# A change to a kernel

A Trainium2 kernel in raw Bass. Each change is traced through the code before it is run; then its result is given, and at the end why.

## The inputs

From the reference program:

~~~python
D_MODEL = 1024
BATCH = 1
SEQ = 256
DEPTH = 2
GRID_W = 64
HEAD_DIM = 128
ATTN_WIDTH = D_MODEL
N_HEADS = ATTN_WIDTH // HEAD_DIM
N_KV_HEADS = 2
GROUP = N_HEADS // N_KV_HEADS
KV_WIDTH = N_KV_HEADS * HEAD_DIM
Q_BLOCK = 128
ROPE_THETA = 10000.0
ROPE_HALF = HEAD_DIM // 2
POOL_WINDOWS = (2, 4, 8, 16)
N_POOL_GROUPS = 4
POOL_WIDTH = D_MODEL // 2
POOL_GROUP_DIM = POOL_WIDTH // N_POOL_GROUPS
IN_COLS = ATTN_WIDTH + 2 * KV_WIDTH + POOL_WIDTH + 2 * D_MODEL
N_PEER_HEADS = 8
PEER_QUERY_DIM = 512
SUBKEY_DIM = PEER_QUERY_DIM // 2
N_KEYS = 128
N_EXPERTS = N_KEYS * N_KEYS
PEER_TOPK = 16
TOKEN_BLOCK = 128
N_ADA = 6
EPS = 1e-6
CTX_LEN = 256
N_HEADS_2 = 16
HEAD_DIM_2 = D_MODEL // N_HEADS_2
D_FF = 2816
N_MIXERS = 2
NA_KH_MAX = 8
NA_KW = 16
NA_QC = 16
NA_KBW = 2 * NA_KW
CONV_W = 3
ROPE_BASE = 10000.0
N_MOD = 9
N_NA_LAYERS = (DEPTH + N_MIXERS - 1) // N_MIXERS
N_CONV_LAYERS = DEPTH // N_MIXERS
DN_ALPHA = (2.0 * DEPTH) ** 0.25
LN_EPS = 1e-6
def setup_inputs(seed=0):
    out = dict(first_inputs(seed))
    for name, value in second_inputs(seed + 1).items():
        if name != "x":
            out[name + "_2"] = value
    return out
def setup_inputs(seed=0):
    import zlib
    import numpy as np
    out = dict(_drawn_inputs(seed))
    spreads = {}
    factors = {'ada_b': 3.935,
     'norm_mix_w': 3.745,
     'q_norm_w': 8.0,
     'k_norm_w': 8.0,
     'pool_scale': 4.09,
     'norm_ffn_w': 2.795,
     'ctx_2': 200.0,
     'ada_b_2': 4.44,
     'na_rpb_2': 64.0,
     'c_ctx_2': 8.0}
    for name, (base, spread) in spreads.items():
        noise = np.random.default_rng([zlib.crc32(name.encode()), seed]).standard_normal(out[name].shape)
        drawn = base * np.exp(spread * noise) if base else spread * noise
        out[name] = jnp.asarray(drawn.astype(out[name].dtype))
    for name, factor in factors.items():
        out[name] = (out[name] * factor).astype(out[name].dtype)
    return out
~~~

## The kernel

This version passes the check below. Parts that the changes do not touch are left out, as marked.

~~~python
from collections import namedtuple
import numpy as np
import concourse.bass as bass
from concourse import mybir
from concourse.alu_op_type import AluOpType as ALU
F32 = mybir.dt.float32
F32R = mybir.dt.float32r
U32 = mybir.dt.uint32
ACT = mybir.ActivationFunctionType
AX = mybir.AxisListType
P = 128
D = 1024
KT = D // P
T = 256
TT = T // P
DEPTH = 2
GRID_W = 64
EPS = 1e-6
HEADS, KV_HEADS, HEAD_DIM = 8, 2, 128
# ... lines 20 to 22 left out
ROW_UNITS = 12
# ... lines 24 to 26 left out
HEADS2, HEAD_DIM2 = 16, 64
# ... lines 28 to 73 left out
def plan():
# ... lines 75 to 102 left out
    add("na_o", KT, True)
# ... lines 104 to 130 left out
    for name, units, split, source, groups in rows:
        before = ROW_UNITS if name.startswith("w_in") else 0
        out[name] = Stage(name, units, split, source, place[name, 0], s, r, g - before)
# ... lines 134 to 146 left out
def operands_made():
# ... lines 148 to 151 left out
    order += [(name, KT) for name in ("ffn.0.0", "ffn.0.0.x", "kv_ctx", "qkv", "na_o", "ffn.0.1", "ffn.1.0", "conv_in",
# ... lines 153 to 158 left out
BOUNDARIES = ("na_o", "ffn.0.1", "ffn.1.0", "conv_o", "ffn.1.1")
NORM_OF = {"na_o": (0, 1), "ffn.0.1": (0, 2), "ffn.1.0": (1, 0), "conv_o": (1, 1), "ffn.1.1": (1, 2)}
def column_places():
    at, out = 0, {}
# ... lines 163 to 166 left out
TABLES = [("ident", P), ("iota", P), ("cos1", T), ("sin1", T), ("inv_count", POOL_GROUPS * T),
          ("cos2", T), ("sin2", T), ("cos2_q", T), ("sin2_q", T), ("swap2", P), ("mask", GRID_W)]
def table_places():
    at, out = 0, {}
# ... lines 171 to 182 left out
        self.at = {}
    def __call__(self, name, k=1):
        self.at[name] = self.at.get(name, 0) + k
        return self.at[name]
def build(nc, ctx, stream, columns, tables, x_in, ctx_in, rpb, c_rows, norm_rows, head_rows, h_spill, c_spill, gate_spill, out):
    stages, order, place, spans, folded_units, fold_at, _ = plan()
    fold_after = folds_after()
    made = operands_made()
# ... lines 191 to 194 left out
    def sem(name):
        return ctx.enter_context(nc.semaphore(name))
    X = sb("X", [P, KT, T])
    XHL = sb("XHL", [P, KT, 2, T], F32R)
    XH, XL = XHL[:, :, 0, :], XHL[:, :, 1, :]
# ... lines 200 to 214 left out
    c_rows_at = side[:, 0:2 * D]
    c_query = side[:, 0:D].rearrange("p (n w) -> p n w", w=D // 2)
# ... lines 217 to 222 left out
    ident = sb("ident", [P, P])
# ... lines 224 to 229 left out
        at = 72 * DEPTH if side else 72 * l
# ... lines 231 to 235 left out
    c_kept = sb("c_kept", [P, 2, D // 2])
    small = sb("small", [P, 64])
    UNREAD = 62
    XT = X[:, :, :].rearrange("p k t -> p (k t)").rearrange("p (n w) -> p n w", w=D)
# ... lines 240 to 243 left out
    def stat(at, n=1):
        return small[:, at:at + n]
    TOTAL, LOCAL, SPREAD, APART, BETWEEN, MEAN, VARIANCE, DEVIATION, INVERSE, OFFSET = (0, 4, 8, 12, 14, 16, 18, 20, 22, 24)
    banks = [ctx.enter_context(nc.psum_tensor(f"bank{i}", [P, 512], F32)) for i in range(8)]
    def A(at, n):
        return arena[:, at:at + n]
    def tiles(at, n, w=T):
# ... lines 251 to 254 left out
        at = col_at[name][0]
# ... lines 256 to 265 left out
    QUERY, SCORES, REPL, CAND, CREPL, EQ, PICK = 0, 8192, 12288, 14336, 16384, 18432, 20480
    VALS, IDXU, IDXF = 22528, 22784, 23040
    TOPV, TOPU, TOPA, TOPB, TMPU = 23296, 23424, 23552, 23680, 24192
    CHOICES = 24320
    CANDIDATES = 4 * TOPK + 4 * (TOPK - 4)
    DECODE, DECODED = 25088, 25088 + 5 * P
    CTX, BIAS, X2, TAB2, RMS2 = 0, 2048, 10240, 14336, 16128
# ... lines 273 to 278 stand in the diff
    GATED, SQUARED = 12288, 14336
    X2HL = in_arena("X2HL", [P, KT, 2, T], X2, F32R)
    first_pair = (XH, XL, XHL[:, :, :, :].rearrange("p k two t -> p k (two t)"))
    second_pair = (X2HL[:, :, 0, :], X2HL[:, :, 1, :], X2HL[:, :, :, :].rearrange("p k two t -> p k (two t)"))
    pool_pair = (in_arena("pool_h", [P, POOL_GROUPS, T], POOLX, F32R)[:, :, :],
                 in_arena("pool_l", [P, POOL_GROUPS, T], POOLX + POOL_GROUPS * T, F32R)[:, :, :])
    merged_pair = (in_arena("merged_h", [P, KT, T], MERGED, F32R)[:, :, :],
# ... lines 286 to 292 left out
    def heads_of(at, tt, keys=False):
        first = at + tt * TOKEN_HEADS
        return A(first + D, KV_HEADS * HEAD_DIM) if keys else A(first, D)
# ... lines 296 to 304 left out
    c_experts = tiles(SUMS + D, 2, D // 2)
    unread_experts, unread_ffn = tiles(SUMS, 2, D // 2), tiles(QT, 2, D // 2)
    token_sums = tiles(SUMS, TT, D)
# ... lines 308 to 313 left out
    def norm_row(n, which, half):
        at = NORM_ROWS[n] + D * which + HALF * half
# ... lines 316 to 342 left out
    xh_ready = sem("xh_ready")
    xl_ready = sem("xl_ready")
# ... lines 345 to 348 left out
    dve_step = sem("dve_step")
# ... lines 350 to 356 left out
    swapped = sem("swapped")
    roped = sem("roped")
    gates_sig = sem("gates_sig")
    scores_ready = sem("scores_ready")
    negmax_ready = sem("negmax_ready")
    exp_done = sem("exp_done")
    probs_ready = sem("probs_ready")
# ... lines 364 to 369 stand in the diff
    sum_turned = sem("sum_turned")
    route_scores = sem("route_scores")
    route_evacuated = sem("route_evacuated")
    top_shifted = sem("top_shifted")
    top_exp = sem("top_exp")
    choices_ready = sem("choices_ready")
# ... lines 376 to 432 left out
    def ctx_tile_at(j, late):
        k, rest = divmod(j - late - CTX_FROM, 3)
# ... lines 435 to 440 left out
    def _(sp):
# ... lines 442 to 454 left out
        sp.dma_start(c_kept[:, :, :], c_rows[0, :, :].rearrange("p (n w) -> p n w", w=D // 2)).then_inc(c_loaded, 16)
# ... lines 456 to 515 left out
    def _(pool):
        pool.dma_start(X[:, :, :], x_in).then_inc(x_loaded, 16)
        pool.dma_start(cols[:, :], columns).then_inc(prepared, 16)
        pool.dma_start(ident[:, :], tables[:, tab_at["ident"][0]:tab_at["ident"][0] + P]).then_inc(prepared, 16)
        pool.dma_start(iota[:, :], tables[:, tab_at["iota"][0]:tab_at["iota"][0] + P]).then_inc(prepared, 16)
        pool.memset(mean_d[:, :], 1.0 / D).then_inc(constants_set, 1)
# ... lines 522 to 525 left out
        for n in range(2):
            pool.dma_start(c_rows_at[:, n * D:(n + 1) * D], c_rows[1 + n, :, :]).then_inc(rows_loaded, 16)
        for l in range(DEPTH):
            if l:
                pool.wait_ge(xl_ready, made["w_in.1"])
                pool.dma_start(c_query, c_spill[0, :, :].rearrange("p (n w) -> p n w", w=D // 2))\
                    .then_inc(query_c_loaded, 16)
                pool.dma_start(c_experts, c_spill[0, :, :].rearrange("p (n w) -> p n w", w=D // 2))\
# ... lines 534 to 538 left out
            if l == 0:
                pool.wait_ge(c_ready, 2)
                for n in range(2):
                    pool.dma_start(c_spill[n, :, :], c_rows_at[:, n * D:(n + 1) * D]).then_inc(c_stored, 16)
                pool.wait_ge(c_stored, 32)
            else:
                pool.wait_ge(folded, folds_by("fold1.1", 47))
                pool.dma_start(c_kept[:, :, :], c_spill[1, :, :].rearrange("p (n w) -> p n w", w=D // 2))\
# ... lines 547 to 553 left out
        for k in range(KT):
            if k >= 2:
                pool.wait_ge(xl_ready, made["ffn.0.0"] - KT + k - 1)
            pool.dma_start(HS[:, k % 2, :], ctx_in[:, k, :]).then_inc(ctx_staged[k % 2], 16)
        pool.wait_ge(xl_ready, made["ffn.0.0"])
        pool.wait_ge(gate_done, KEYS * DEPTH)
        pool.dma_start(c_ffn, c_spill[0, :, :].rearrange("p (n w) -> p n w", w=D // 2)).then_inc(ffn_c_loaded, 16)
# ... lines 561 to 563 left out
        for qb in range(TT):
            for r2 in range(2):
                row = 2 * qb + r2
                dst = arena[64 * r2:64 * r2 + 64, BIAS + qb * HEADS2 * T:BIAS + (qb + 1) * HEADS2 * T]
                pool.dma_start(dst.rearrange("p (h r) -> p h r", h=HEADS2),
# ... lines 569 to 571 left out
        for n, name in enumerate(("ffn.0.0.x", "qkv")):
            pool.wait_ge(xl_ready, made[name])
# ... lines 574 to 580 left out
        def load_gate(n, name=None, units=(0, 0)):
# ... lines 582 to 584 left out
            for part, k in enumerate(units):
# ... lines 586 to 588 left out
                pool.dma_start(A(GATE_SPREAD, D)[:, at], gate_spill[n:n + 1, at].broadcast_to([P, HALF]))\
                    .then_inc(gate_loaded, 16)
        def load_norm(n, name, units):
            for part, k in enumerate(units):
                beside(name, k)
                which, quarter = divmod(part, 4)
                at = slice(T * quarter, T * (quarter + 1))
                pool.dma_start(A(NORM_ROWS[n] + D * which, D)[:, at],
# ... lines 597 to 609 left out
    def _(act):
# ... lines 611 to 613 left out
        def hi(st, k, i=0, per=0):
            s, q = st.s + k, place[st.name, k]
            for half in range(2):
# ... lines 617 to 620 left out
                act.activation(wh[:, n % 4, :], raw[:, q % 4, HALF * half:HALF * (half + 1)],
                               ACT.Copy).then_inc(hi_ready, 1)
# ... lines 623 to 654 left out
        def second_part(at):
            def evacuate(k, bank, released):
                act.activation(arena[:, bass.ds(at + k * T, T)], bank[:, T:2 * T], ACT.Copy).then_inc(parts_copied, 1)
            return evacuate
        def to_arena(at, func=ACT.Copy, scale=1.0):
# ... lines 660 to 663 left out
        def pairs(st, nin, func, hooks=None, then=None, opened=False):
# ... lines 665 to 673 left out
            def second_parts(j):
# ... lines 675 to 679 left out
                act.activation(AG[:, j % 2, :], banks[4 + (st.g + j) % 2][:, T:2 * T], ACT.Copy).then_inc(parts_copied, 1)
                group_done(st, j * per if j else 1)
                act.activation(AP_[:, j % 2, :], banks[6 + (st.g + j) % 2][:, T:2 * T], ACT.Copy).then_inc(parts_copied, 1)
# ... lines 683 to 719 left out
        def operand(ks, source, shift=None, pair=first_pair):
            for k in ks:
                act.wait_ge(m_ready, seen("m_ready"))
                if shift is None:
                    act.activation(pair[0][:, k, :], source[:, k, :], ACT.Copy).then_inc(xh_ready, 1)
                else:
                    act.activation(pair[0][:, k, :], source[:, k, :], ACT.Identity, bias=shift(k)).then_inc(xh_ready, 1)
# ... lines 727 to 734 left out
        def take_table(func):
            act.activation(small[:, UNREAD:UNREAD + 1], eps[:, 0:1], func)
        def token_root(bank, func, dst, updates=0):
# ... lines 738 to 741 left out
        def copy_sum(st):
            for half in range(2):
                sum_closed(act, st, half)
                act.activation(token_sums[:, 0, HALF * half:HALF * (half + 1)], banks[half][:, :],
                               ACT.Copy).then_inc(sum_copied[0], 1)
# ... lines 747 to 753 left out
        for l in range(DEPTH):
# ... lines 755 to 770 left out
            def normed_heads(tt, heads):
                for h in heads:
                    source = banks[6 + tt][:, (h - HEADS) * P:(h - HEADS + 1) * P] if h >= HEADS else \
                        banks[2 * tt + h // 4][:, (h % 4) * P:(h % 4 + 1) * P]
                    act.activation(A(PROJ + tt * TOKEN_HEADS + h * P, P), source, ACT.Copy,
# ... lines 776 to 788 left out
            for tt in range(TT):
                square_heads(tt, banks[6 + tt], D, KV_HEADS * HEAD_DIM)
            for tt in range(TT):
                act.activation(A(VN, 2 * T).rearrange("p (g n w) -> p g n w", g=KV_HEADS, w=P)[:, :, tt, :],
                               banks[6 + tt][:, T:2 * T].rearrange("p (g w) -> p g w", w=P),
                               ACT.Copy).then_inc(first_values, 1)
# ... lines 795 to 809 left out
            for c in range(5):
                act.wait_ge(head_turned, 5 * l + c + 1)
                act.activation(A(ROPED + 512 * c, 512), banks[TURN_BANKS[c]][:, :], ACT.Copy).then_inc(roped, 1)
# ... lines 813 to 819 left out
            def exps(h):
# ... lines 821 to 823 left out
                for qb in range(TT):
                    if hh >= 2:
                        act.wait_ge(transposed, hh - 1)
                    act.activation(A(PR + (h % 2) * 512 + qb * T, T), banks[HEAD_BANKS[h % 4]][:, qb * T:(qb + 1) * T],
                                   ACT.Exp, bias=small[:, o + 2 + qb:o + 3 + qb], scale=softmax_scale,
                                   accum_out=small[:, o + 4 + qb:o + 5 + qb]).then_inc(exp_done, 1)
# ... lines 830 to 835 left out
            for h in range(HEADS):
                hh = l * HEADS + h
                act.wait_ge(transposed, hh + 1)
                if hh >= 2:
                    act.wait_ge(pv_done, hh - 1)
                act.activation(A(PT + (h % 2) * 512, 512), banks[6 + h % 2][:, :], ACT.Copy).then_inc(pt_copied, 1)
                if h + 2 < HEADS:
                    exps(h + 2)
                act.wait_ge(pv_done, hh + 1)
                act.activation(XH[:, h, :], banks[2 + h % 2][:, 0:T], ACT.Copy).then_inc(xh_ready, 1)
# ... lines 846 to 860 left out
            for c in range(4):
                if c == 3:
                    hi(U, 0)
                for tt in range(TT):
# ... lines 865 to 868 left out
                    act.activation(A(SCORES + tt * LISTS * KEYS + c * 512, 512), banks[6 + tt][:, :],
                                   ACT.Copy).then_inc(route_evacuated, 1)
            def row_highs(j, i=0):
# ... lines 872 to 874 left out
                act.activation(AH[:, j % 2, :], AP_[:, j % 2, :], ACT.Copy).then_inc(row_high, 1)
            first = l * BATCHES
            for u in range(KEYS):
# ... lines 878 to 882 left out
                for b in batches_of(u):
                    act.wait_ge(unweighted_ready, first + b + 1)
                    act.wait_ge(onehots_free, first + b + 1)
                    for n in range(BATCH):
                        t = BATCH * b + n
                        last = act.activation(by_weight[:, b % 2, n * P:(n + 1) * P], unweighted[:, n * P:(n + 1) * P],
                                              ACT.Copy, scale=routed[:, 2, t:t + 1])
# ... lines 890 to 894 left out
                for b in batches_of(u - 2):
# ... lines 896 to 898 left out
                    act.activation(A(b * HOT, HOT), banks[b % 2][:, :], ACT.Copy).then_inc(gate_banks_free, 1)
# ... lines 900 to 910 left out
            for j in range(2 + unrolled // 4 * 4, KEYS):
# ... lines 912 to 914 left out
                if k is not None:
                    act.wait_ge(m_ready, seen("m_ready"))
                    act.activation(XH[:, k, :], HS[:, k % 2, :], ACT.Copy).then_inc(xh_ready, 1)
# ... lines 918 to 921 left out
        ctx_tiles, modul, rms = tiles(CTX, KT), tiles(TMP, KT), A(RMS2, T)
# ... lines 923 to 929 left out
        def order_gate(n):
            act.wait_ge(gate_loaded, 32 * (n + 1))
            act.activation(A(GATE_ROW, D).rearrange("p (k w) -> p k w", w=P),
                           A(GATE_SPREAD, D).rearrange("p (w k) -> p k w", k=KT), ACT.Copy).then_inc(gate_ready, 1)
        def token_statistics(n):
# ... lines 935 to 939 left out
            act.activation(stat(DEVIATION, TT), stat(VARIANCE, TT), ACT.Sqrt, bias=eps[:, 0:1],
                           scale=1.0 / D).then_inc(deviation_ready, 1)
        def boundary(n):
            token_statistics(n)
            act.wait_ge(inverse_ready, n + 1)
            part = XT[:, 0, T:D]
            act.activation(part, part, ACT.Identity, bias=stat(OFFSET), scale=stat(INVERSE)).then_inc(normed_first, 1)
            def round_tile(k):
# ... lines 948 to 951 left out
                act.activation(XH[:, k, :], modul[:, k, :], ACT.Copy).then_inc(xh_ready, 1)
# ... lines 953 to 973 left out
        def values(st, tokens):
            group_done(st, st.units - 1)
            for tt in range(TT):
                for half in range(2):
                    act.activation(A(VNAT + (tokens + tt) * D + HALF * half, HALF), banks[2 * tt + half][:, :],
                                   ACT.Copy).then_inc(v_ready, 1)
# ... lines 980 to 997 left out
        product(st, None, 16, 24, then=stages["na_o"])
        values(st, 0)
        before = DEPTH * HEADS
        def exps2(n):
            act.wait_ge(negmax_ready, before + n + 1)
            if n >= 2:
                act.wait_ge(transposed, before + 2 * (n - 2) + 2)
            o = 8 * (n % 4)
            for i in range(2):
                act.activation(A(PR2 + (n % 2) * 1024 + i * 512, 512), banks[PAIR_BANKS[n % 2] + i][:, :], ACT.Exp,
# ... lines 1008 to 1018 stand in the diff
                    act.wait_ge(pv_done, before + n - 1)
                act.activation(A(PT2 + (n % 2) * 1024 + i * 512, 512), banks[2 + i][:, :],
# ... lines 1021 to 1028 stand in the diff
        take_table(ACT.Sqrt)
        product(stages["na_o"], then=stages["ffn.0.1"], both=True)
        boundary(0)
        pairs(stages["ffn.0.1"], 2, ACT.Silu, {18: lambda: order_gate(1)}, then=stages["ffn.1.0"], opened=True)
        take_table(ACT.Sqrt)
        hi(stages["ffn.1.0"], 1)
        boundary(1)
        pairs(stages["ffn.1.0"], 2, ACT.Silu, {18: lambda: order_gate(2)}, then=stages["conv_in"], opened=True)
# ... lines 1037 to 1053 left out
    def _(dve):
        seen = Seen()
        steps = Steps()
        tt_op = dve.tensor_tensor
        MUL, ADD, SUB = ALU.mult, ALU.add, ALU.subtract
# ... lines 1059 to 1062 left out
        def lo(st, k, i=0, per=0):
            s, q = st.s + k, place[st.name, k]
            for half in range(2):
                n = 2 * s + half
                dve.wait_ge(hi_ready, n + 1 + 2 * per * i)
                tt_op(wl[:, n % 4, :], raw[:, q % 4, HALF * half:HALF * (half + 1)], wh[:, n % 4, :].bitcast(F32),
                      SUB).then_inc(lo_ready, 1)
            if (st.name, k) in fold_after:
                fold(st.name, *fold_after[st.name, k])
        def fold(host, name, n):
            q = place[name, n]
            if name == "fold2":
                l, at = divmod(n, 72)
# ... lines 1076 to 1084 left out
            unit = raw[:, q % 4, :].rearrange("p (n w) -> p n w", w=D // 2)
# ... lines 1086 to 1130 left out
        def pairs(st, nin, combine, hooks=None, then=None, opened=False):
# ... lines 1132 to 1148 left out
            def middle(j, i, body):
# ... lines 1150 to 1166 left out
                tt_op(AL[:, j % 2, :], AP_[:, j % 2, :], AH[:, j % 2, :].bitcast(F32), SUB).then_inc(act_ready, 1)
# ... lines 1168 to 1198 left out
        def rest(ks, source, shift=None, pair=first_pair):
            for k in ks:
                dve.wait_ge(xh_ready, seen("xh_ready"))
                high = pair[0][:, k, :].bitcast(F32)
                if shift is None:
                    tt_op(pair[1][:, k, :], source[:, k, :], high, SUB).then_inc(xl_ready, 1)
                else:
                    dve.scalar_tensor_tensor(pair[1][:, k, :], source[:, k, :], shift(k), high, ADD,
                                             SUB).then_inc(xl_ready, 1)
# ... lines 1208 to 1240 left out
        def stream_sum(st, factor, view, semaphore):
            for half in range(2):
                sum_closed(dve, st, half)
                dve.tensor_copy(token_sums[:, 1, HALF * half:HALF * (half + 1)], banks[2 + half][:, :])\
                   .then_inc(sum_copied[1], 1)
            for k in range(KT):
                if k % 2 == 0:
                    dve.wait_ge(sum_turned, seen("sum_turned"))
                dve.scalar_tensor_tensor(view[:, k, :], turned_sum(k), factor(k), view[:, k, :], MUL,
# ... lines 1250 to 1256 stand in the diff
            step(dve.tensor_scalar(coef[:, 0, :], modulation(l, base, 1, side), 1.0, None, ADD))
            settle()
            if bias is not None:
                step(tt_op(coef[:, 1, :], column(bias, 0, KT), coef[:, 0, :], MUL))
                settle()
                step(tt_op(coef[:, 1, :], coef[:, 1, :], modulation(l, base, 0, side), ADD))
# ... lines 1263 to 1270 left out
        for l in range(DEPTH):
# ... lines 1272 to 1402 left out
            tt_op(pm, pm, u, SUB).then_inc(pool_ready, 1)
# ... lines 1404 to 1414 left out
            def maxes(h):
# ... lines 1416 to 1418 left out
                step(dve.reduce_max(small[:, o:o + 2], banks[HEAD_BANKS[h % 4]][:, :].rearrange("p (q k) -> p q k", q=TT), AX.X))
                settle()
                dve.tensor_scalar(small[:, o + 2:o + 4], small[:, o:o + 2], -softmax_scale, None, MUL)\
                   .then_inc(negmax_ready, 1)
            def normalise(h):
                hh = l * HEADS + h
                o = (h % 4) * 8
                dve.wait_ge(exp_done, 2 * (hh + 1))
                step(dve.reciprocal(small[:, o + 6:o + 8], small[:, o + 4:o + 6]))
                settle()
                for qb in range(TT):
                    p = A(PR + (h % 2) * 512 + qb * T, T)
                    dve.tensor_scalar(p, p, small[:, o + 6 + qb:o + 7 + qb], None, MUL).then_inc(probs_ready, 1)
# ... lines 1432 to 1452 left out
            for h in range(HEADS):
# ... lines 1454 to 1457 left out
                dve.wait_ge(xh_ready, seen("xh_ready"))
                tt_op(XL[:, h, :], banks[2 + h % 2][:, 0:T], XH[:, h, :].bitcast(F32), SUB).then_inc(xl_ready, 1)
# ... lines 1460 to 1483 left out
            for tt in range(TT):
# ... lines 1485 to 1544 left out
                tt_op(tiles(RW, PEER_HEADS, TOPK), topv, topv[:, :, 0:1].broadcast_to([P, PEER_HEADS, TOPK]),
                      SUB).then_inc(top_shifted, 1)
# ... lines 1547 to 1585 left out
            for tt in range(TT):
                dve.wait_ge(top_exp, seen("top_exp"))
                w3 = tiles(CHOICES + 384 * tt + 256, PEER_HEADS, TOPK)
                step(dve.reduce_sum(small[:, 0:PEER_HEADS], w3, AX.X))
                settle()
                step(dve.reciprocal(small[:, 8:8 + PEER_HEADS], small[:, 0:PEER_HEADS]))
                settle()
                tt_op(w3, w3, small[:, 8:16].unsqueeze(2).broadcast_to([P, PEER_HEADS, TOPK]),
# ... lines 1594 to 1624 left out
            def row_lows(j, i=0):
# ... lines 1626 to 1628 left out
                tt_op(AL[:, j % 2, :], AP_[:, j % 2, :], AH[:, j % 2, :].bitcast(F32), SUB).then_inc(row_ready, 1)
# ... lines 1630 to 1650 left out
            for j in range(2 + unrolled // 4 * 4, KEYS):
# ... lines 1652 to 1662 left out
                if k is not None:
                    dve.wait_ge(xh_ready, seen("xh_ready"))
                    tt_op(XL[:, k, :], HS[:, k % 2, :], XH[:, k, :].bitcast(F32), SUB).then_inc(xl_ready, 1)
# ... lines 1666 to 1669 left out
        ctx_tiles, modul, rms = tiles(CTX, KT), tiles(TMP, KT), A(RMS2, T)
# ... lines 1671 to 1686 left out
        def centre(view, tile_wise=True):
            dve.wait_ge(stat_ready, seen("stat_ready"))
            for k in range(KT):
                tt_op(view[:, k, :], view[:, k, :], banks[6][:, 0:T], SUB).then_inc(centred, 1)
# ... lines 1691 to 1737 left out
        def masked(n):
            dve.wait_ge(bias_loaded, 16 * TT * 2)
            part = A(BIAS, TT * HEADS2 * T).rearrange("p (n c) -> p n c", c=GRID_W)[:, n * eighth:(n + 1) * eighth, :]
            step(tt_op(part, part, spread(mask, eighth), ADD))
        eighth = TT * HEADS2 * ROWS // 8
# ... lines 1743 to 1765 left out
        def rope2(at, cos, sin, c, n):
            x = tiles(at + 512 * c, 2)
            step(tt_op(tiles(TMP, 2), x, spread(cos, 2), MUL))
# ... lines 1769 to 1773 left out
            tt_op(x, x, tiles(TMP, 2), ADD).then_inc(roped, 1)
# ... lines 1775 to 1779 left out
        for c, (a, b) in enumerate(((18, 20), (20, 21), (21, 23), (23, 24))):
            rope2(KTL, cos2, sin2, c, 4 + c)
            update_view((4 + c,))
            product(st, None, a, b, then=stages["na_o"])
        before = DEPTH * HEADS
        def maxes2(n):
            t, qb = divmod(n, 2)
            o = 8 * (n % 4)
            for i in range(2):
                bank = banks[PAIR_BANKS[n % 2] + i]
                dve.wait_ge(scores_ready, before + 2 * n + i + 1)
                step(tt_op(bank[:, 0:T], bank[:, 0:T], A(BIAS + (qb * HEADS2 + 2 * t + i) * T, T), ADD))
            for i in range(2):
                dve.wait_ge(dve_step, steps.n - 1)
# ... lines 1794 to 1818 stand in the diff
            operand_coefficients(next_l, next_base, 0, f"ln_g.{l}.{which}", f"ln_b.{l}.{which}")
        def lo_half(st, k, half):
            n, q = 2 * (st.s + k) + half, place[st.name, k]
            dve.wait_ge(hi_ready, n + 1)
            tt_op(wl[:, n % 4, :], raw[:, q % 4, HALF * half:HALF * (half + 1)], wh[:, n % 4, :].bitcast(F32),
                  SUB).then_inc(lo_ready, 1)
        def token_sums_closed(st, n):
# ... lines 1826 to 1863 left out
            step(tt_op(stat(APART, TT), stat(LOCAL, TT), stat(LOCAL + TT, TT), SUB))
# ... lines 1865 to 1879 left out
        def boundary(st, n, then):
# ... lines 1881 to 1885 left out
            for tt, a, b in ((0, 0, T), (1, 0, T), (1, T, D)):
# ... lines 1887 to 1923 left out
        def ffn(name, l, which, n, then, after=None):
# ... lines 1925 to 1937 left out
        product(stages["na_o"], None, then=stages["ffn.0.1"])
        boundary(stages["na_o"], 0, stages["ffn.0.1"])
# ... lines 1940 to 2014 left out
    def _(pe):
# ... lines 2016 to 2025 left out
        def tile(st, k, i, per, out, pair):
            awaited = st.name in made and k == 0 and per == 0
            for half in range(2):
                n = 2 * (st.s + k) + half
                pe.wait_ge(lo_ready, n + 1 + 2 * per * i)
                for kk in range(4):
                    kt = 4 * half + kk
                    if awaited:
                        pe.wait_ge(xl_ready, made[st.name] - KT + kt + 1)
                    last = three(out, n, P * kk, P * (kk + 1), pair[0][:, kt, :], pair[1][:, kt, :], kt == 0,
                                 kt == KT - 1)
                last.then_inc(halves_free, 1)
        def merged_passes(out, n, a, b, pair, kt):
            high, both = pair[0][:, kt, :], pair[2][:, kt, :]
            if kt < KT - 1:
                pe.matmul(out, wh[:, n % 4, a:b], both, start=kt == 0, stop=False, skip_group_check=True)
# ... lines 2042 to 2051 left out
        def merged_opening(st, outs, pair):
            for half in range(2):
                pe.wait_ge(lo_ready, 2 * (st.s + 1) + half + 1)
                for kk in range(4):
                    kt = 4 * half + kk
                    pe.wait_ge(xl_ready, made[st.name] - KT + kt + 1)
                    for c in range(2):
                        last = merged_passes(outs[c], 2 * (st.s + c) + half, P * kk, P * (kk + 1), pair, kt)
                        if kk == 3 and (half or c == 0):
                            last.then_inc(halves_free, 1 + (half and c))
        def opening(st, outs, pair, shared):
            for half in range(2):
                pe.wait_ge(lo_ready, 2 * (st.s + 1) + half + 1)
                for kk in range(4):
                    kt = 4 * half + kk
                    pe.wait_ge(xl_ready, made[st.name] - KT + kt + 1)
                    for c in range(2):
                        last = three(outs[c], 2 * (st.s + c) + half, P * kk, P * (kk + 1), pair[0][:, kt, :],
                                     pair[1][:, kt, :], kt == 0 and not (shared and c), kt == KT - 1 and not
# ... lines 2071 to 2073 left out
        def product(st, a=0, b=None, pair=first_pair, opened=False, merged=False):
            b = st.units if b is None else b
            def one(k, i, per):
# ... lines 2077 to 2080 left out
                elif merged:
                    pe.wait_ge(xl_ready, made[st.name])
# ... lines 2083 to 2126 left out
        def query_rows(st):
            for k in range(KT):
                pe.wait_ge(xl_ready, made[st.name] - KT + k + 1)
# ... lines 2130 to 2138 left out
        def key_rows(st):
            for k in range(KT):
                n = 2 * (st.s + KT) + k
                pe.wait_ge(lo_ready, n + 1)
                for tt in range(TT):
# ... lines 2144 to 2146 left out
                    last = pe.matmul(out, XL[:, k, at], wh[:, n % 4, :], start=False, stop=k == KT - 1)
                last.then_inc(halves_free, 1)
        def value_rows(st, a, b, pair):
            for k in range(a, b):
                kt = k - (st.units - KT)
                for half in range(2):
                    n = 2 * (st.s + k) + half
                    pe.wait_ge(lo_ready, n + 1)
                    for tt in range(TT):
                        out, at = banks[2 * tt + half][:, :], slice(tt * P, (tt + 1) * P)
                        high, low = pair[0][:, kt, at], pair[1][:, kt, at]
                        pe.matmul(out, high, wh[:, n % 4, :], start=kt == 0, stop=False)
                        pe.matmul(out, high, wl[:, n % 4, :], start=False, stop=False)
                        last = pe.matmul(out, low, wh[:, n % 4, :], start=False, stop=kt == KT - 1)
# ... lines 2161 to 2208 left out
        def turn_sum():
            for half in range(2):
# ... lines 2211 to 2213 left out
                for o in range(4 * half, 4 * half + 4):
                    for tt in range(TT):
                        last = pe.transpose(turned_sum(o)[:, tt * P:(tt + 1) * P], token_sums[:, tt, o * P:(o + 1) * P],
                                            ident[:, :])
# ... lines 2218 to 2231 left out
        for l in range(DEPTH):
# ... lines 2233 to 2241 left out
            for c in range(5):
                for h in (2 * c, 2 * c + 1):
                    for tt in range(TT):
                        last = pe.transpose(banks[TURN_BANKS[c]][:, (h % 2) * T + tt * P:(h % 2) * T + (tt + 1) * P],
                                            A(ROT + tt * TOKEN_HEADS + h * P, P), ident[:, :])
# ... lines 2247 to 2257 left out
            def scores(h):
                for qb in range(TT):
                    last = pe.matmul(banks[HEAD_BANKS[h % 4]][:, qb * T:(qb + 1) * T], A(ROPED + h * T + qb * P, P),
                                     A(ROPED + (8 + h // 4) * T, T), start=True, stop=True)
                last.then_inc(scores_ready, 1)
            def begin_projection(kt):
                st = stages[f"attn_o.{l}"]
                n = 2 * st.s + kt // 4
                if kt == 0:
                    pe.wait_ge(exp_done, 2 * HEADS * l + 2 * (HEADS - 3))
                    pe.wait_ge(lo_ready, 2 * st.s + 2)
                for k in (kt, kt + 1):
                    pe.wait_ge(xl_ready, made[st.name] - HEADS + k + 1)
                    last = three(banks[4 + st.g % 2][:, 0:T], n, P * (k % 4), P * (k % 4 + 1), first_pair[0][:, k, :],
                                 first_pair[1][:, k, :], k == 0, k == KT - 1)
                if kt % 4 == 2:
                    last.then_inc(halves_free, 1)
            def turn_probs(h):
                hh = l * HEADS + h
                pe.wait_ge(probs_ready, 2 * (hh + 1))
                if h >= 2:
                    pe.wait_ge(pt_copied, hh - 1)
                for qb in range(TT):
                    for kt in range(TT):
                        last = pe.transpose(banks[6 + h % 2][:, kt * T + qb * P:kt * T + (qb + 1) * P],
                                            A(PR + (h % 2) * 512 + qb * T + kt * P, P), ident[:, :])
# ... lines 2284 to 2290 left out
            for k in range(POOL_GROUPS):
                pe.wait_ge(xl_ready, made[st.name] - POOL_GROUPS + k + 1)
# ... lines 2293 to 2296 left out
            for h in range(HEADS):
                hh = l * HEADS + h
                if h + 3 < HEADS:
                    if h:
                        pe.wait_ge(exp_done, 2 * hh)
# ... lines 2302 to 2307 left out
                if h >= 2:
                    pe.wait_ge(xl_ready, made[f"attn_o.{l}"] - HEADS + h - 1)
                else:
                    pe.wait_ge(pool_gated, 4 * l + 3 + h)
                for kt in range(TT):
                    last = pe.matmul(banks[2 + h % 2][:, 0:T], A(VN + (h // 4) * T + kt * P, P),
                                     A(PT + (h % 2) * 512 + kt * T, T), start=kt == 0, stop=kt == TT - 1)
                last.then_inc(pv_done, 1)
# ... lines 2316 to 2349 left out
            for u in range(KEYS):
# ... lines 2351 to 2354 left out
                if u == TURN_AT:
                    for tt in range(TT):
                        pe.wait_ge(choices_ready, seen("choices_ready"))
                        for n in range(3):
                            last = pe.transpose(banks[tt][:, n * P:(n + 1) * P], A(CHOICES + 384 * tt + n * P, P),
                                                ident[:, :])
# ... lines 2361 to 2415 left out
        before = DEPTH * HEADS
        def scores2(n):
            t, qb = divmod(n, 2)
            at = t * T
            for keys, k_at in enumerate((KTL, KTC)):
                for i in range(2):
                    part = slice(64 * i, 64 * i + 64)
                    if n >= 2 and keys == 0:
                        pe.wait_ge(exp_done, 2 * before + 2 * (n - 2) + i + 1)
                    last = pe.matmul(banks[PAIR_BANKS[n % 2] + i][:, keys * T:(keys + 1) * T],
                                     arena[part, QT + at + qb * P:QT + at + (qb + 1) * P],
                                     arena[part, k_at + at:k_at + at + T], start=True, stop=True)
                    if keys:
# ... lines 2429 to 2435 stand in the diff
                    last = pe.transpose(banks[2 + i][:, kt * P:(kt + 1) * P],
# ... lines 2437 to 2453 stand in the diff
        pe.wait_ge(roped, 5 * DEPTH + 8)
        pe.wait_ge(v_ready, 6)
        scores2(1)
        scores2(2)
        pe.wait_ge(v_ready, 8)
        turn_probs2(0)
        for n in range(HEADS2):
            if n + 3 < HEADS2:
                scores2(n + 3)
# ... lines 2463 to 2468 stand in the diff
                for half in range(2):
                    n = 2 * (st.s + k) + half
                    pe.wait_ge(lo_ready, n + 1)
                    for tt in range(TT):
                        out, at = banks[2 * tt + half][:, :], slice(tt * P, (tt + 1) * P)
                        high, low = XH[:, k, at], XL[:, k, at]
# ... lines 2475 to 2480 left out
        def boundary(n):
            pe.wait_ge(local_mean, len(CHUNKS) * n + 1)
            keep_busy(18, banks[4])
            for o in range(KT):
# ... lines 2485 to 2489 left out
                for tt in range(TT):
                    last = pe.transpose(turned_tile(n, o)[:, tt * P:(tt + 1) * P], XT[:, tt, o * P:(o + 1) * P],
                                        ident[:, :])
                if o % 2:
                    last.then_inc(pair_turned, 1)
        projection_rows(stages["na_o"], 0, KT - 1)
        pe.wait_ge(view_ready, 1 + 2 * KT)
        pe.wait_ge(xl_ready, made["na_o"])
        for tt in range(TT):
            for o in range(KT):
                last = pe.transpose(banks[4 + 2 * tt + o // 4][:, (o % 4) * P:(o % 4 + 1) * P],
                                    X[:, o, tt * P:(tt + 1) * P], ident[:, :])
        last.then_inc(base_turned, 1)
        projection_rows(stages["na_o"], KT - 1, KT)
# ... lines 2504 to 2517 left out
def shape_tables():
    at, n = table_places()
# ... lines 2520 to 2523 left out
    put("ident", np.eye(P, dtype=np.float32))
# ... lines 2525 to 2550 left out
    rope("2", HEAD_DIM2, 10000.0 ** (-np.arange(16) / 16))
    for name in ("cos2", "sin2"):
        a, w = at[name]
        put(name + "_q", out[:, a:a + w] * HEAD_DIM2 ** -0.5)
# ... lines 2555 to 2564 left out
def column_units(w):
    return w.reshape(D, -1, P).transpose(1, 2, 0)
def fill_stream(i):
# ... lines 2568 to 2570 left out
        at = stages[name].source
        stream[at:at + len(units)] = units
    for l in range(DEPTH):
        w, k_end = i["w_in"][l], HEADS * HEAD_DIM + 2 * KV_HEADS * HEAD_DIM
        put(f"w_in.{l}", np.concatenate([
            w[:, :D].reshape(KT, P, UNIT),
            w[:, D:k_end].reshape(KT // 2, 2, P, HALF).transpose(0, 2, 1, 3).reshape(KT // 2, P, UNIT),
# ... lines 2578 to 2601 left out
    at = stages["qkv"].source + 2 * KT
    stream[at:at + KT] = i["na_w_qkv_2"][0][:, 2 * D:].reshape(KT, P, UNIT)
    put("na_o", i["na_w_out_2"][0].reshape(KT, P, UNIT))
# ... lines 2605 to 2608 left out
    at, n = column_places()
# ... lines 2610 to 2630 left out
def skewed_bias(rpb):
    pad = GRID_W - NA_KW
    padded = np.zeros((HEADS2, RPB_H, RPB_W + 2 * pad), np.float32)
    padded[:, :, pad:pad + RPB_W] = rpb
    rows = [padded[:, :, GRID_W - 1 - qc:2 * GRID_W - 1 - qc] for qc in range(GRID_W)]
    return np.stack(rows).reshape(GRID_W, HEADS2, RPB_H * GRID_W)
def kernel(**inputs):
# ... lines 2638 to 2641 left out
    arrays = {
        "stream": fill_stream(i), "columns": fill_columns(i), "tables": shape_tables(),
        "x_t": transposed_tokens(i["x"]), "ctx_t": transposed_tokens(i["ctx_2"]), "rpb": skewed_bias(i["na_rpb_2"][0]),
        "c_rows": np.stack([np.tile(i[name].reshape(1, D), (P, 1)) for name in ("c", "c_2", "c_ctx_2")]),
# ... lines 2646 to 2651 left out
    out = nc.dram_tensor("out_t", (P, TT, D), F32, kind="ExternalOutput").ap()
    h_spill = nc.dram_tensor("h_spill", (KEYS, P, T), F32, kind="Internal").ap()
    c_spill = nc.dram_tensor("c_spill", (2, P, D), F32, kind="Internal").ap()
    gate_spill = nc.dram_tensor("gate_spill", (len(BOUNDARIES), D), F32, kind="Internal").ap()
# ... lines 2656 to 2659 left out
    return np.ascontiguousarray(y.transpose(1, 0, 2).reshape(T, D))[None]
~~~

## The check

Each version is built for the chip and then run in the instruction-level simulator with its race detector on. The run must end, and the outputs must be finite and agree with the reference within bounds. A version can fail by a data race, a semaphore race, a deadlock, NaN or inf, wrong values, a read of memory that it has not written, or a refusal by the build. The simulator fills memory that was never written with NaN and refuses most reads of bytes that still belong to an earlier tile.

## Change 1, to the kernel above

~~~diff
--- before.py
+++ after.py
@@ -273,6 +273,7 @@
     QT, KTL, KTC, TMP, VNAT = 16384, 18432, 22528, 26624, 28672
     ZSQ = VNAT
     PR2, PT2 = 10240, 12288
+    HEAD_TOKENS = TMP
     CONV, CU, CT = 16384, 2048, 4352
     GATE_ROW, GATE_SPREAD = 0, 1024
     NORM_ROWS = (22528, 24576, 28672, 30720, 6400)
@@ -364,6 +365,8 @@
     transposed = sem("transposed")
     pt_copied = sem("pt_copied")
     pv_done = sem("pv_done")
+    second_scaled = sem("second_scaled")
+    second_turned = sem("second_turned")
     pool_ready = sem("pool_ready")
     pool_gated = sem("pool_gated")
     sum_copied = [sem(f"sum_copied{i}") for i in range(TT)]
@@ -1008,11 +1011,13 @@
                                bias=small[:, o + 2 + i:o + 3 + i], scale=1.0,
                                accum_out=small[:, o + 4 + i:o + 5 + i]).then_inc(exp_done, 1)
         def head_pair_out(t):
-            act.wait_ge(pv_done, before + 2 * t + 2)
-            act.activation(XH[:, t, :], banks[6 + t % 2][:, 0:T], ACT.Copy).then_inc(xh_ready, 1)
+            act.wait_ge(second_turned, 2 * t + 2)
+            act.activation(XH[:, t, :], banks[7][:, 0:T], ACT.Copy).then_inc(xh_ready, 1)
         exps2(0)
         exps2(1)
         for n in range(HEADS2):
+            if n % 2 and n > 1:
+                head_pair_out(n // 2 - 1)
             for i in range(2):
                 act.wait_ge(transposed, before + 2 * n + i + 1)
                 if n >= 2:
@@ -1021,8 +1026,6 @@
                                ACT.Copy).then_inc(pt_copied, 1)
             if n + 2 < HEADS2:
                 exps2(n + 2)
-            if n % 2 == 0 and n:
-                head_pair_out(n // 2 - 1)
             if n == 9:
                 order_gate(0)
         head_pair_out(KT - 1)
@@ -1250,7 +1253,7 @@
                                          ADD).then_inc(semaphore, 1)
         def rest_of_head(k):
             dve.wait_ge(xh_ready, seen("xh_ready"))
-            tt_op(XL[:, k, :], banks[6 + k % 2][:, 0:T], XH[:, k, :].bitcast(F32), SUB).then_inc(xl_ready, 1)
+            tt_op(XL[:, k, :], banks[7][:, 0:T], XH[:, k, :].bitcast(F32), SUB).then_inc(xl_ready, 1)
         def modulation(l, base, n, side):
             return second_mod(l, base + 8 * n, base + 8 * (n + 1), side)
         def operand_coefficients(l, base, side, weight, bias=None):
@@ -1794,25 +1797,34 @@
                 step(dve.reduce_max(small[:, o + i:o + i + 1], banks[PAIR_BANKS[n % 2] + i][:, :], AX.X))
             settle()
             dve.tensor_scalar(small[:, o + 2:o + 4], small[:, o:o + 2], -1.0, None, MUL).then_inc(negmax_ready, 1)
-        def normalise2(n):
+        def inverse2(n):
             o = 8 * (n % 4)
             dve.wait_ge(exp_done, 2 * before + 2 * n + 2)
             step(dve.reciprocal(small[:, o + 6:o + 8], small[:, o + 4:o + 6]))
+        def scaled2(n):
+            o = 8 * (n % 4)
+            dve.wait_ge(pv_done, before + n + 1)
             settle()
+            if n >= 2:
+                dve.wait_ge(second_turned, n - 1)
             for i in range(2):
-                p = A(PR2 + (n % 2) * 1024 + i * 512, 512)
-                dve.tensor_scalar(p, p, small[:, o + 6 + i:o + 7 + i], None, MUL).then_inc(probs_ready, 1)
+                dve.tensor_scalar(A(HEAD_TOKENS + (n % 2) * P + i * HEAD_DIM2, HEAD_DIM2),
+                                  banks[6][:, i * HEAD_DIM2:(i + 1) * HEAD_DIM2], small[:, o + 6 + i:o + 7 + i], None,
+                                  MUL).then_inc(second_scaled, 1)
         maxes2(0)
         maxes2(1)
-        normalise2(0)
+        inverse2(0)
         maxes2(2)
         for n in range(HEADS2):
+            if n:
+                scaled2(n - 1)
             if n + 1 < HEADS2:
-                normalise2(n + 1)
+                inverse2(n + 1)
+            if n % 2 and n > 1:
+                rest_of_head(n // 2 - 1)
             if n + 3 < HEADS2:
                 maxes2(n + 3)
-            if n % 2 == 0 and n:
-                rest_of_head(n // 2 - 1)
+        scaled2(HEADS2 - 1)
         rest_of_head(KT - 1)
         add_bias(0, 2, 48, 72)
         def coefficients(l, which, next_l, next_base):
@@ -2429,7 +2441,7 @@
                         last.then_inc(scores_ready, 1)
         def turn_probs2(n):
             for i in range(2):
-                pe.wait_ge(probs_ready, 2 * before + 2 * n + i + 1)
+                pe.wait_ge(exp_done, 2 * before + 2 * n + i + 1)
                 if n:
                     pe.wait_ge(pt_copied, 2 * 8 + 2 * (n - 1) + i + 1)
                 for kt in range(4):
@@ -2437,17 +2449,24 @@
                                         A(PR2 + (n % 2) * 1024 + i * 512 + kt * P, P), ident[:, :])
                 last.then_inc(transposed, 1)
         def values2(n):
-            t, qb = divmod(n, 2)
-            if qb == 0 and t >= 2:
-                pe.wait_ge(xl_ready, made["na_o"] - KT + t - 1)
+            t = n // 2
+            if n:
+                pe.wait_ge(second_scaled, 2 * n)
             for i in range(2):
                 pe.wait_ge(pt_copied, 2 * 8 + 2 * n + i + 1)
-            for kt in range(4):
-                for i in range(2):
-                    last = pe.matmul(banks[6 + t % 2][64 * i:64 * i + 64, qb * P:(qb + 1) * P],
-                                     A(VNAT + kt * D + (2 * t + i) * HEAD_DIM2, HEAD_DIM2),
-                                     A(PT2 + (n % 2) * 1024 + i * 512 + kt * P, P), start=kt == 0, stop=kt == 3)
+            for i in range(2):
+                for kt in range(4):
+                    last = pe.matmul(banks[6][:, i * HEAD_DIM2:(i + 1) * HEAD_DIM2],
+                                     A(PT2 + (n % 2) * 1024 + i * 512 + kt * P, P),
+                                     A(VNAT + kt * D + (2 * t + i) * HEAD_DIM2, HEAD_DIM2), start=kt == 0, stop=kt == 3)
             last.then_inc(pv_done, 1)
+        def turn_head(n):
+            t, qb = divmod(n, 2)
+            pe.wait_ge(second_scaled, 2 * n + 2)
+            if qb == 0 and t:
+                pe.wait_ge(xl_ready, made["na_o"] - KT + t)
+            pe.transpose(banks[7][:, qb * P:(qb + 1) * P], A(HEAD_TOKENS + (n % 2) * P, P),
+                         ident[:, :]).then_inc(second_turned, 1)
         pe.wait_ge(roped, 5 * DEPTH + 5)
         scores2(0)
         value_rows(stages["qkv"], 23, 24, second_pair)
@@ -2463,6 +2482,9 @@
             if n + 1 < HEADS2:
                 turn_probs2(n + 1)
             values2(n)
+            if n:
+                turn_head(n - 1)
+        turn_head(HEADS2 - 1)
         def projection_rows(st, a, b):
             for k in range(a, b):
                 pe.wait_ge(xl_ready, made[st.name] - KT + k + 1)
~~~

### Trace

1. The diff, hunk by hunk.
 - `HEAD_TOKENS = TMP`: a name for arena columns from 26624.
 - Two semaphores, `second_scaled` and `second_turned`.
 - ACT `head_pair_out(t)`: new wait, reads `banks[7][:, 0:T]`; the call moves from even n to the head of odd n > 1.
 - DVE `rest_of_head`: reads `banks[7]`.
 - DVE `normalise2` splits into `inverse2` (`small`) and `scaled2` (bank 6 into HEAD_TOKENS); the loop is reordered.
 - PE `turn_probs2` waits on `exp_done`.
 - PE `values2` swaps operands and writes bank 6; new `turn_head` transposes into bank 7.
 - PE loop gains `turn_head(n - 1)`, and a final `turn_head(15)`.

2. Arena bytes of HEAD_TOKENS. `A(HEAD_TOKENS + (n % 2) * P + i * HEAD_DIM2, HEAD_DIM2)` covers 26624..26880. VNAT begins at 28672, PR2 and PT2 lie in 10240..14336, and the norm rows nearest end at 26624. Is TMP still live? `rope2` writes `tiles(TMP, 2)`, 512 columns over the same bytes, on DVE. The final `tt_op(x, x, tiles(TMP, 2), ADD).then_inc(roped, 1)` reads them; PE waits `roped` at `5 * DEPTH + 8` before `scores2(1)`, and DVE passes `maxes2(1)` on those scores before `scaled2(0)`. The old contents are finished with. Later, `modul` uses TMP at the boundary, after `rest_of_head(7)`, which follows the last turn through `second_turned` and `xh_ready`.

3. Shapes. Old: V stationary, PT moving, output [64 dims, 128 tokens]. New: stationary `A(PT2 + ..., P)` is [128 keys, 128 queries], moving V is [128 keys, 64], so `banks[6][:, i*64:(i+1)*64]` is [128 queries, 64 dims]. The scale `small[:, o + 6 + i]` is per partition, hence per query, which now is the softmax row. Deferring the division past the sum over keys is algebraically the same. The transpose gives [128 dims, 128 queries] at `qb * P`, with head i at partitions 64i, the old layout. DVE reads one PSUM tensor and one SBUF scalar and writes SBUF; PE reads SBUF and writes PSUM. All are legal.

4. PSUM flags in bank 6. Does the second head's `start` destroy the first? The loops are now `i` outer and `kt` inner: head 0 finishes with `stop=kt == 3` before head 1 starts. Per the Trainium skill's PSUM page, `first_mm` clears bits over the bank and leaves the data alone; columns 0..63 keep their closed sum, and columns 64..127 are overwritten. The two transposes in bank 7 likewise do not accumulate. Nothing is lost.

5. Bank 6 reuse. `values2(0)` follows the rope and value stages. `values2(1)` waits `second_scaled` 2, both halves of `scaled2(0)`; `values2(8)` waits 16; `values2(15)` waits 30. `scaled2(n)` waits `pv_done` at `before + n + 1`: 1, 9, 16 over `before`. The single increment is on the last matmul, and the TensorE page states that matmuls complete in program order. Write and read of the bank alternate without overlap.

6. HEAD_TOKENS slots. `scaled2(2)` waits `second_turned` 1, so `turn_head(0)` has read slot 0; `scaled2(8)` waits 7, `turn_head(6)`; `scaled2(15)` waits 14, `turn_head(13)`. `turn_head(n)` waits `second_scaled` 2n+2, so both 64-column parts are written before the 128-column read. No unwritten column is read.

7. Bank 7. `turn_head(2t)` waits `made["na_o"] - KT + t`, so `rest_of_head(t-1)` is done. `turn_head(2t+1)` needs no such wait: PE already passed it, and ACT reads the bank only at `second_turned` 2t+2. For t=0: ACT waits 2; t=3: 8; t=7: 16. DVE reads after ACT through `xh_ready`. PE, ACT and DVE accesses are ordered, so no bank collision.

8. `small` slots. `inverse2(n)` writes o+6 as a step; `scaled2(n)` calls `settle()` before using it, a loop trip later. Is o+6 overwritten first? At trip m the order is `scaled2(m-1)`, `inverse2(m+1)`, `maxes2(m+3)`. Slot (m+3)%4 equals (m-1)%4, used by the maxima just after `scaled2(m-1)`, and those write only o..o+3. `inverse2(m+3)` comes two trips later, behind further settles on the same in-order engine. The accumulator o+4 for n+4 is written by ACT only after `negmax_ready` for n+4, which DVE issues after `inverse2(n)`. It closes.

9. PR2 and PT2. `turn_probs2(n)` waits `exp_done` 2·before+2n+i+1, the raw exponentials. DVE no longer touches PR2, so ACT writer and PE reader remain; `exps2(n)` still waits the transposes of n-2. PT2(n) is rewritten after `pv_done` of n-2. `probs_ready` loses its late increments, and the printed second-attention wait on it is gone too; the remaining printed wait is in the first attention's `turn_probs`.

10. Deadlock, first trips.
 - DVE prologue: maxima 0, 1, inverse 0, maxima 2. PE issues scores 0, 1; scores 2 wait for exp 0, which needs only maxima 0. ACT does exps 0, 1.
 - PE trip 0: scores 3 after exp 1, turns 1 after `pt_copied` 0, values 0.
 - DVE trip 0: inverse 1, maxima 3.
 - PE trip 1: scores 4 after exp 2, turns 2 after `pt_copied` 1, values 1 after `scaled2(0)`, `turn_head(0)`.
 - DVE trip 1: `scaled2(0)` needs only values 0, then inverse 2 and maxima 4.
 - PE trip 2: ends with `turn_head(1)`, which needs `scaled2(1)`, first in DVE trip 2.

11. Middle odd trip, 7. ACT trip 7 begins `head_pair_out(2)`, needing `turn_head(5)` from PE trip 6. PE trip 6 needs exp 7, `pt_copied` 6 and `scaled2(5)`, all issued before the engines' trip 7. ACT then copies PT 7. PE trip 7: scores 10 need exp 8 (ACT trip 6); turns 8 need `pt_copied` 7; values 7 need `scaled2(6)`, at the head of DVE trip 7; `turn_head(6)` needs `rest_of_head(2)`. DVE trip 7 reaches that after `inverse2(8)`, which needs exp 8, already due, and before `maxes2(10)`. Would the old placement after `maxes2` or the exps matter? The new placement does not depend on it: no cycle.

12. Last trip, 15. DVE: `scaled2(14)`, `rest_of_head(6)`, `scaled2(15)`, `rest_of_head(7)`. PE: values 15, `turn_head(14)` after seven finished tiles, `turn_head(15)` after `second_scaled` 32. ACT's final `head_pair_out(7)` waits 16, exactly the sixteen turns. `xh_ready` and `xl_ready` still gain eight each in order. The projection uses banks 0..3 after `turn_head(15)`, whose chain covers the last softmax reads; the base transposes into banks 4..7 wait `made["na_o"]`.

13. Weighing. No fault was met. Left-out lines hold the definitions of `step`, `settle` and `PAIR_BANKS`, and any unseen use of TMP. The riskiest new access is the refill of bank 7 by `turn_head(2t)`, closed by `pe.wait_ge(xl_ready, made["na_o"] - KT + t)`, with `rest_of_head` placed early enough in the odd trip. The forecast is that the version passes.

Verdict before the run: it passes the check (chance of passing: 90 in 100).

### Result

The version passed the check.

## Why change 1 passed

A near version failed with a data race:

~~~text
PsumBankConflict: PSUM bank conflict (core 0): DVE READ(bank6) and the earlier PE WRITE(bank6) both use PSUM bank 6, partitions 0-31, and nothing orders them: the earlier instruction is PE instruction #16942 and engine DVE is only synchronized with PE instructions through #16926.
Prior Instruction I-34147 :  PE Matmult out=[dt.float32@bank6_set+448:[[512, 128], [1, 64]]] in=[dt.float32@arena_set+31808:[[32768, 128], [1, 64]], dt.float32@arena_set+14208:[[32768, 128], [1, 128]]] start_tensor_calc=False stop_tensor_calc=True tile_size=(128, 128) tile_position=(0, 0)  update:S[pv_done]++1
[cut]
~~~

From that version to this one (the hunks that bear on the fault; 6 others are left out):

~~~diff
--- before.py
+++ after.py
@@ -1810,7 +1809,6 @@
                 dve.wait_ge(second_turned, n - 1)
             for i in range(2):
-                at = T + qb * P + i * HEAD_DIM2
                 dve.tensor_scalar(A(HEAD_TOKENS + (n % 2) * P + i * HEAD_DIM2, HEAD_DIM2),
-                                  banks[6 + t % 2][:, at:at + HEAD_DIM2], small[:, o + 6 + i:o + 7 + i], None,
+                                  banks[6][:, i * HEAD_DIM2:(i + 1) * HEAD_DIM2], small[:, o + 6 + i:o + 7 + i], None,
                                   MUL).then_inc(second_scaled, 1)
         maxes2(0)
@@ -2452,13 +2450,12 @@
                 last.then_inc(transposed, 1)
         def values2(n):
-            t, qb = divmod(n, 2)
-            if qb == 0 and t >= 2:
-                pe.wait_ge(xl_ready, made["na_o"] - KT + t - 1)
+            t = n // 2
+            if n:
+                pe.wait_ge(second_scaled, 2 * n)
             for i in range(2):
                 pe.wait_ge(pt_copied, 2 * 8 + 2 * n + i + 1)
             for i in range(2):
-                at = T + qb * P + i * HEAD_DIM2
                 for kt in range(4):
-                    last = pe.matmul(banks[6 + t % 2][:, at:at + HEAD_DIM2],
+                    last = pe.matmul(banks[6][:, i * HEAD_DIM2:(i + 1) * HEAD_DIM2],
                                      A(PT2 + (n % 2) * 1024 + i * 512 + kt * P, P),
                                      A(VNAT + kt * D + (2 * t + i) * HEAD_DIM2, HEAD_DIM2), start=kt == 0, stop=kt == 3)
~~~

The easiest break is two engines inside one PSUM bank at once. `scaled2(n - 1)` makes DVE read product n-1 while PE moves on to product n. The new version keeps every product in bank 6, and this makes PE wait for both DVE reads first:

`if n: pe.wait_ge(second_scaled, 2 * n)`

In the near version `values2` had no such wait, only an `xl_ready` wait for `qb == 0 and t >= 2` and the `pt_copied` waits on ACT. It wrote `banks[6 + t % 2]` at `T + qb * P + i * HEAD_DIM2`, so both halves of a pair shared a bank in different columns. The message prints column 448 = 256 + 128 + 64, so qb = 1 and i = 1. Its V address 31808 = 28672 + 3·1024 + 64 gives kt = 3 and t = 0. The write is therefore the last matmul of `values2(1)`. The DVE read is likely `scaled2(0)`, which needs only the first `pv_done` and reads columns from 256. The message does not print that read.

The deciding rule is the message's: same bank and partitions, nothing ordering them. The Trainium skill's PSUM page agrees: disjoint columns of one bank and quadrant still collide. The page predicts an error and wrong data on a chip; not run.

The trace in hindsight. The forecast was right. Step 5 decided it: it takes `values2(1)` waiting for `second_scaled` 2, the wait the near version lacked. Recounted, 16 for `values2(8)` and 30 for `values2(15)` also hold, as do the turn counts in steps 6, 7 and 12. Step 8 miscounts once: `inverse2(n)` runs in trip n-1 and `scaled2(n)` in trip n+1, so the use comes two trips later, not one; its conclusion stands. Step 8 leans on `step` and `settle`, and step 12 on bank assignments, whose definitions are left out; step 13 admits both, naming `PAIR_BANKS`. Step 13 ranked the bank 7 refill as riskiest, while the near run failed in bank 6; step 5 had closed that one. The pass settles, for the simulator, the slot reuse in `small` and the loop order of steps 10 to 12.

To carry over. When a matmul's result is read by another engine before the next matmul fills the same PSUM bank, check that the next matmul waits for that read even if the columns differ.
